# Finer-grained waits and reordered matmuls on the tensor engine around the PEER query projection and the first key scores

A Trainium2 kernel in raw Bass, reviewed for correctness before it was run.

## The reference

~~~python
import math
import jax, jax.numpy as jnp
from jax import lax
import numpy as np
D_MODEL = 1024
BATCH = 1
SEQ = 512
DEPTH = 1
N_MEM = 256
HEAD_DIM = 64
SSD_HEADS = 6
SSD_WIDTH = SSD_HEADS * HEAD_DIM
SSD_GROUPS = 2
SSD_STATE = 64
SSD_CONV = 4
SSD_CHUNK = 128
SSD_CONV_CH = SSD_WIDTH + 2 * SSD_GROUPS * SSD_STATE
SB_HEADS = 6
SB_WIDTH = SB_HEADS * HEAD_DIM
SB_BLOCK = 128
MEM_HEADS = 4
MEM_WIDTH = MEM_HEADS * HEAD_DIM
D_MIX = SSD_WIDTH + SB_WIDTH + MEM_WIDTH
IN_SPLITS = [SSD_WIDTH, SSD_CONV_CH, SSD_HEADS, SB_WIDTH, SB_WIDTH, SB_WIDTH, MEM_WIDTH]
D_IN = sum(IN_SPLITS)
PEER_HEADS = 8
PEER_NKEYS = 128
PEER_EXPERTS = PEER_NKEYS * PEER_NKEYS
PEER_DKEY = 128
PEER_TOPK = 16
PEER_BLOCK = 128
EPS = 1e-6
kernel_name = "hymba_ssd_stickbreak_peer_trunk"
def rmsnorm(x, g):
    xf = x.astype(jnp.float32)
    y = xf * lax.rsqrt(jnp.mean(xf * xf, axis=-1, keepdims=True) + EPS)
    return (y * g.astype(jnp.float32)).astype(x.dtype)
def causal_depthwise_conv(x, w, b):
    k_w, ch = w.shape
    y = lax.conv_general_dilated(
        x, w.astype(x.dtype)[:, None, :], window_strides=(1,), padding=[(k_w - 1, 0)],
        dimension_numbers=("NWC", "WIO", "NWC"), feature_group_count=ch)
    return y + b.astype(x.dtype)
def ssd_scan(xh, dt, a, bm, cm):
    bsz, seqlen, nh, hp = xh.shape
    ns = bm.shape[-1]
    q = SSD_CHUNK
    nc = seqlen // q
    xdt = (xh * dt[..., None]).reshape(bsz, nc, q, nh, hp)
    adt = (dt * a).reshape(bsz, nc, q, nh)
    bm = bm.reshape(bsz, nc, q, nh, ns)
    cm = cm.reshape(bsz, nc, q, nh, ns)
    a_cs = jnp.cumsum(adt, axis=2)
    seg = a_cs[:, :, :, None, :] - a_cs[:, :, None, :, :]
    causal = jnp.tril(jnp.ones((q, q), dtype=bool))[None, None, :, :, None]
    lmat = jnp.exp(jnp.where(causal, seg, -jnp.inf))
    y_diag = jnp.einsum("bclhn,bcshn,bclsh,bcshp->bclhp", cm, bm, lmat, xdt)
    decay_s = jnp.exp(a_cs[:, :, -1:, :] - a_cs)
    states = jnp.einsum("bclhn,bclh,bclhp->bchpn", bm, decay_s, xdt)
    chunk_decay = jnp.exp(a_cs[:, :, -1, :])
    def step(h, inp):
        s_c, d_c = inp
        return h * d_c[:, :, None, None] + s_c, h
    h0 = jnp.zeros((bsz, nh, hp, ns), dtype=jnp.float32)
    _, h_in = lax.scan(step, h0, (jnp.swapaxes(states, 0, 1), jnp.swapaxes(chunk_decay, 0, 1)))
    h_in = jnp.swapaxes(h_in, 0, 1)
    y_off = jnp.einsum("bclhn,bchpn,bclh->bclhp", cm, h_in, jnp.exp(a_cs))
    return (y_diag + y_off).reshape(bsz, seqlen, nh, hp)
def ssd_mixer(u_z, u_xbc, u_dt, conv_w, conv_b, dt_bias, a_log, d_skip, norm_g):
    bsz, seqlen, _ = u_z.shape
    xbc = jax.nn.silu(causal_depthwise_conv(u_xbc, conv_w, conv_b))
    xs, bs, cs = jnp.split(xbc, [SSD_WIDTH, SSD_WIDTH + SSD_GROUPS * SSD_STATE], axis=-1)
    rep = SSD_HEADS // SSD_GROUPS
    xh = xs.reshape(bsz, seqlen, SSD_HEADS, HEAD_DIM).astype(jnp.float32)
    bm = jnp.repeat(bs.reshape(bsz, seqlen, SSD_GROUPS, SSD_STATE), rep, axis=2).astype(jnp.float32)
    cm = jnp.repeat(cs.reshape(bsz, seqlen, SSD_GROUPS, SSD_STATE), rep, axis=2).astype(jnp.float32)
    dt = jax.nn.softplus(u_dt.astype(jnp.float32) + dt_bias.astype(jnp.float32))
    a = -jnp.exp(a_log.astype(jnp.float32))
    y = ssd_scan(xh, dt, a, bm, cm) + xh * d_skip.astype(jnp.float32)[:, None]
    y = y.reshape(bsz, seqlen, SSD_WIDTH)
    return rmsnorm(y * jax.nn.silu(u_z.astype(jnp.float32)), norm_g)
def stick_breaking_attention(q, k, v):
    bsz, seqlen, nh, dh = q.shape
    q = jnp.transpose(q, (0, 2, 1, 3))
    k = jnp.transpose(k, (0, 2, 1, 3))
    v = jnp.transpose(v, (0, 2, 1, 3))
    scale = dh ** -0.5
    outs = []
    for i in range(seqlen // SB_BLOCK):
        start = i * SB_BLOCK
        end = start + SB_BLOCK
        qb = q[:, :, start:end]
        kp = k[:, :, :end]
        vp = v[:, :, :end]
        z = jnp.einsum("bhqd,bhkd->bhqk", qb, kp).astype(jnp.float32) * scale
        strict = jnp.arange(end)[None, :] < jnp.arange(start, end)[:, None]
        log_beta = jax.nn.log_sigmoid(z)
        log_keep = jnp.where(strict, jax.nn.log_sigmoid(-z), 0.0)
        suffix = lax.cumsum(log_keep, axis=3, reverse=True) - log_keep
        w = jnp.where(strict, jnp.exp(log_beta + suffix), 0.0)
        outs.append(jnp.einsum("bhqk,bhkd->bhqd", w.astype(vp.dtype), vp))
    out = jnp.concatenate(outs, axis=2)
    return jnp.transpose(out, (0, 2, 1, 3)).reshape(bsz, seqlen, nh * dh)
def memory_cross_attention(q, mk, mv, qg, kg):
    bsz, seqlen, nh, dh = q.shape
    q = rmsnorm(q, qg)
    mk = rmsnorm(mk, kg)
    s = jnp.einsum("bshd,bmhd->bhsm", q, mk).astype(jnp.float32) * (dh ** -0.5)
    p = jax.nn.softmax(s, axis=-1)
    o = jnp.einsum("bhsm,bmhd->bshd", p.astype(mv.dtype), mv)
    return o.reshape(bsz, seqlen, nh * dh)
def peer_ffn(h, wq, keys, u_tab, v_tab):
    bsz, seqlen, d = h.shape
    t = bsz * seqlen
    hf = h.reshape(t, d)
    q = (hf @ wq).reshape(t, PEER_HEADS, 2, PEER_DKEY // 2)
    scores = jnp.einsum("thcd,hcnd->thcn", q, keys).astype(jnp.float32)
    s_top, i_top = lax.top_k(scores, PEER_TOPK)
    cand = s_top[:, :, 0, :, None] + s_top[:, :, 1, None, :]
    cand_idx = i_top[:, :, 0, :, None] * PEER_NKEYS + i_top[:, :, 1, None, :]
    best, pos = lax.top_k(cand.reshape(t, PEER_HEADS, PEER_TOPK * PEER_TOPK), PEER_TOPK)
    eidx = jnp.take_along_axis(cand_idx.reshape(t, PEER_HEADS, PEER_TOPK * PEER_TOPK), pos, axis=-1)
    gates = jax.nn.softmax(best, axis=-1)
    def block(args):
        xb, ib, gb = args
        act = jax.nn.gelu(jnp.einsum("thkd,td->thk", u_tab[ib], xb).astype(jnp.float32), approximate=False)
        w = (gb * act).astype(xb.dtype)
        return jnp.einsum("thk,thkd->td", w, v_tab[ib])
    nb = t // PEER_BLOCK
    out = lax.map(block, (hf.reshape(nb, PEER_BLOCK, d),
                          eidx.reshape(nb, PEER_BLOCK, PEER_HEADS, PEER_TOPK),
                          gates.reshape(nb, PEER_BLOCK, PEER_HEADS, PEER_TOPK)))
    return out.reshape(bsz, seqlen, d)
def setup_inputs(seed: int = 0) -> dict:
    key = jax.random.key(seed)
    ks = jax.random.split(key, 24)
    f32 = jnp.float32
    L = DEPTH
    def nrm(k, shape, scale):
        return jax.random.normal(k, shape, dtype=f32) * scale
    def gain(k, shape):
        return 1.0 + 0.05 * jax.random.normal(k, shape, dtype=f32)
    dt0 = jnp.exp(jax.random.uniform(ks[5], (L, SSD_HEADS), dtype=f32,
                                     minval=math.log(1e-3), maxval=math.log(1e-1)))
    dt_bias = dt0 + jnp.log(-jnp.expm1(-dt0))
    a_log = jnp.log(jax.random.uniform(ks[6], (L, SSD_HEADS), dtype=f32, minval=1.0, maxval=16.0))
    return {
        "x": nrm(ks[0], (BATCH, SEQ, D_MODEL), 1.0),
        "mem": nrm(ks[1], (BATCH, N_MEM, D_MODEL), 1.0),
        "norm1_g": gain(ks[2], (L, D_MODEL)),
        "w_in": nrm(ks[3], (L, D_MODEL, D_IN), D_MODEL ** -0.5),
        "conv_w": nrm(ks[4], (L, SSD_CONV, SSD_CONV_CH), SSD_CONV ** -0.5),
        "conv_b": nrm(ks[7], (L, SSD_CONV_CH), 0.02),
        "dt_bias": dt_bias,
        "a_log": a_log,
        "d_skip": gain(ks[8], (L, SSD_HEADS)),
        "ssd_norm_g": gain(ks[9], (L, SSD_WIDTH)),
        "sb_out_g": gain(ks[10], (L, SB_WIDTH)),
        "mem_norm_g": gain(ks[11], (L, D_MODEL)),
        "w_mem_kv": nrm(ks[12], (L, D_MODEL, 2 * MEM_WIDTH), D_MODEL ** -0.5),
        "mq_norm_g": gain(ks[13], (L, HEAD_DIM)),
        "mk_norm_g": gain(ks[14], (L, HEAD_DIM)),
        "mem_out_g": gain(ks[15], (L, MEM_WIDTH)),
        "w_out": nrm(ks[16], (L, D_MIX, D_MODEL), D_MIX ** -0.5),
        "norm2_g": gain(ks[17], (L, D_MODEL)),
        "peer_wq": nrm(ks[18], (L, D_MODEL, PEER_HEADS * PEER_DKEY), D_MODEL ** -0.5),
        "peer_keys": nrm(ks[19], (L, PEER_HEADS, 2, PEER_NKEYS, PEER_DKEY // 2), (PEER_DKEY // 2) ** -0.5),
        "peer_u": nrm(ks[20], (L, PEER_EXPERTS, D_MODEL), D_MODEL ** -0.5),
        "peer_v": nrm(ks[21], (L, PEER_EXPERTS, D_MODEL), PEER_HEADS ** -0.5),
    }
def reference(x, mem, norm1_g, w_in, conv_w, conv_b, dt_bias, a_log, d_skip, ssd_norm_g,
              sb_out_g, mem_norm_g, w_mem_kv, mq_norm_g, mk_norm_g, mem_out_g, w_out,
              norm2_g, peer_wq, peer_keys, peer_u, peer_v):
    bsz, seqlen, _ = x.shape
    split_pts = list(np.cumsum(IN_SPLITS)[:-1])
    for l in range(DEPTH):
        h = rmsnorm(x, norm1_g[l])
        proj = h @ w_in[l]
        u_z, u_xbc, u_dt, q_sb, k_sb, v_sb, q_mem = jnp.split(proj, split_pts, axis=-1)
        y_ssd = ssd_mixer(u_z, u_xbc, u_dt, conv_w[l], conv_b[l], dt_bias[l], a_log[l],
                          d_skip[l], ssd_norm_g[l])
        hs = (bsz, seqlen, SB_HEADS, HEAD_DIM)
        y_sb = stick_breaking_attention(q_sb.reshape(hs), k_sb.reshape(hs), v_sb.reshape(hs))
        y_sb = rmsnorm(y_sb, sb_out_g[l])
        mem_kv = rmsnorm(mem, mem_norm_g[l]) @ w_mem_kv[l]
        mk, mv = jnp.split(mem_kv, 2, axis=-1)
        mhs = (bsz, N_MEM, MEM_HEADS, HEAD_DIM)
        y_mem = memory_cross_attention(q_mem.reshape(bsz, seqlen, MEM_HEADS, HEAD_DIM),
                                       mk.reshape(mhs), mv.reshape(mhs), mq_norm_g[l], mk_norm_g[l])
        y_mem = rmsnorm(y_mem, mem_out_g[l])
        y = jnp.concatenate([y_ssd.astype(x.dtype), y_sb.astype(x.dtype), y_mem.astype(x.dtype)], axis=-1) @ w_out[l]
        x = x + y.astype(x.dtype)
        h2 = rmsnorm(x, norm2_g[l])
        x = x + peer_ffn(h2, peer_wq[l], peer_keys[l], peer_u[l], peer_v[l]).astype(x.dtype)
    return x
_drawn_inputs = setup_inputs
def setup_inputs(seed=0):
    import zlib
    import numpy as np
    out = dict(_drawn_inputs(seed))
    spreads = {}
    factors = {'conv_b': 3.287}
    for name, (base, spread) in spreads.items():
        noise = np.random.default_rng([zlib.crc32(name.encode()), seed]).standard_normal(out[name].shape)
        drawn = base * np.exp(spread * noise) if base else spread * noise
        out[name] = __import__('jax').numpy.asarray(drawn.astype(out[name].dtype))
    for name, factor in factors.items():
        out[name] = (out[name] * factor).astype(out[name].dtype)
    return out
~~~

## The kernel before

This version passed the check below.

Parts that the change does not touch are left out, as marked.

~~~python
from contextlib import ExitStack
import numpy as np
import concourse.bass as bass
from concourse import mybir
F32 = mybir.dt.float32
F32R = mybir.dt.float32r
U32 = mybir.dt.uint32
ALU = mybir.AluOpType
ACT = mybir.ActivationFunctionType
AX = mybir.AxisListType
P = 128
D = 1024
DC = D // P
T = 512
NT = T // P
M = 256
MT = M // P
HD = 64
SSD_H, SSD_G, CONV = 6, 2, 4
HPG = SSD_H // SSD_G
SSD_W = SSD_H * HD
CONV_CH = SSD_W + 2 * SSD_G * HD
SC, CC = SSD_W // P, CONV_CH // P
SB_H, SB_W = 6, 384
MEM_H, MEM_W = 4, 256
EPS = 1e-6
PH = 8
NK = 128
TOPK = 16
HK = PH * TOPK
NE = NK * NK
TG = P
TD = T - TG
DT = TD // P
NEG = -3.0e38
CHUNKS = ([("xbc", SSD_W + P * i) for i in range(CC)]
# ... lines 37 to 41 left out
CHUNK_OF, LAST_USE = {}, []
# ... lines 43 to 46 left out
DT_COL, V_COL = SSD_W + CONV_CH, SSD_W + CONV_CH + SSD_H + 2 * SB_W
VD = SB_W + SSD_H
SPLIT = [n for n, (kind, _) in enumerate(CHUNKS) if n >= 2 and kind in ("xbc", "q", "k", "z", "qm")]
RING = 8
T0_BANKS, TURN_BANKS = (5, 6), (7, 0)
PASSES = NK // 4
UR = 8
ROUTE_AT = [0, 0, 36, 72]
ROUTE_U, ROUTE_DOTS = 18, 8
HOT_AT = [20, 56, 92]
REST_AT = 108
EARLY_DOTS = 4
SPLIT_HEADS = 2
WQ_EARLY = 3
WIDE, NARROW = [4, 5, 5, 4, 5], [3, 4, 4, 3, 4]
TICK_WORK = 4 * WIDE + [6] + NARROW + [0] + NARROW + [0, 3, 2, 9, 9, 10, 2, 10, 9, 9]
TICKS = len(TICK_WORK)
PAIR_AT = [sum(TOPK // (b + 1) for b in range(a)) for a in range(TOPK)]
PAIRS = PAIR_AT[-1] + 1
SOFT_TICK = 33
AHEAD = 2
FIRST_DOWN = 113
CHUNK_T = 32
CPT = P // CHUNK_T
CHUNKS_G = TD // CHUNK_T
# ... lines 72 to 75 left out
SOFT_AT = [lowered_at(t, SOFT_TICK) + 1 for t in range(NT)]
LAST_U = [0, 4, 8, 14, 20, PASSES]
SB_N = 1280
SB_AT = (0, 512, 1024, 896)
SB_PART = {"A": slice(0, 512), "B": slice(512, 1024), "C": slice(1024, 1280)}
SB_KEYS = {"A": (0,), "B": (1, 3), "C": (2,)}
STEPS = [("ssd", 0, 0), ("mem", 0, 0), ("sv", 2, 0), ("st", 0, 0), ("mem", 0, 1), ("ssd", 0, 1), ("mem", 0, 2),
# ... lines 83 to 87 left out
def step_jobs(kind, c, t):
    if kind == "ssd":
        return [f"{a}{t}" for a in ("tr", "cb", "dec", "segA", "segB", "ea") if not (a == "ea" and t == 0)]
    if kind == "st":
        return [f"st{t}"] if t < NT - 1 else []
# ... lines 93 to 99 left out
PROJ = [("Z", 0), "q1", "k1", "q2", ("K", 0), "k2", ("K", 1), "z0", ("V", 0), ("Z", 1), "z1", "z2", "qm0", ("K", 2), "qm1",
        ("K", 3), "ssqm", "mk0", ("V", 1), ("Z", 2), "mk1", "rowm", "mv0", "mv1", ("K", 4), "mkss0", "mkss1", "qmss", ("K", 5)]
JOBS = (["xbc0", "xbc1", "xbc2", "ssqx", "xbc3", "rowx", "xbc4"] + [f"v{t}" for t in range(NT)] + ["q0", "k0"]
# ... lines 103 to 105 left out
JOB = {name: n for n, name in enumerate(JOBS)}
def trunk(nc, xT_d, x_d, memT_d, wch_d, wv_d, par_d, dtb_d, alog_d, g2row_d, wout_d, wq_d, keys_d,
          uT_d, u_d, v_d, out_d):
    gates_d = nc.dram_tensor("gates_scratch", [P, CHUNKS_G, NK, CHUNK_T], F32).ap()
    acts_d = nc.dram_tensor("acts_scratch", [NK, P, TD], F32).ap()
    x1_d = nc.dram_tensor("x1_scratch", [P, NT, D], F32).ap()
    ctx = ExitStack()
    with ctx:
        def sem(name):
            return ctx.enter_context(nc.semaphore(name))
        def sb(name, shape, dt=F32, where=ctx):
            return where.enter_context(nc.sbuf_tensor(name, shape, dt))
        psum = ctx.enter_context(nc.psum_tensor("psum", [P, 8, 512], F32))
        def at(kib, name, shape, dt=F32):
            with ExitStack() as place:
                if kib:
                    place.enter_context(nc.sbuf_tensor(f"below_{name}", [P, int(kib * 256)], F32))
                return place.enter_context(nc.sbuf_tensor(name, shape, dt))
# ... lines 124 to 168 left out
        pq0, h2T0 = at(9, "pq0", [P, PH, P]), at(180, "h2T0", [P, DC, P])
        hhi, hlo = at(127, "hhi", [P, DC, TD], F32R), at(139, "hlo", [P, DC, TD], F32R)
        urow = [at(151 + 4 * k if k < 6 else 195 + 4 * (k - 6), f"urow{k}", [P, D])[:] for k in range(UR)]
        pqT, act_s = at(45, "pqT", [P, PH, TD]), at(57, "act_s", [P, 4, TD])
# ... lines 173 to 226 left out
        def _(sp):
# ... lines 228 to 278 left out
            for i in range(NK - 4):
# ... lines 280 to 286 left out
                k, now = divmod(i - FIRST_DOWN, 3)
                if now == 0 and 0 <= k < 4:
                    if k == 0:
                        sp.wait_ge(s["g_full"], 16 * DT + 2)
# ... lines 291 to 300 left out
            def turn(q, last):
                for r in range(8):
                    if last and r >= 4:
                        return
                    k = r % 4
# ... lines 306 to 309 left out
                    load_a(k, 8 * q + (r + 4))
                    if k == 3 and not last:
                        load_g(r // 4, 2 * q + (r // 4 + 2))
            for n, (a, b) in enumerate(zip(LAST_U, LAST_U[1:])):
# ... lines 314 to 317 left out
                with sp.Fori(a // 2, min(b, PASSES - 2) // 2) as q:
                    turn(q, False)
            turn(PASSES // 2 - 1, True)
            sp.dma_start(x1b, x1_d).then_inc(s["x_in"], 16)
# ... lines 322 to 388 left out
        def _(pe):
# ... lines 390 to 416 left out
            def channels(name, n, rhs, width):
                if n in SPLIT:
# ... lines 419 to 421 left out
                    for c in range(DC):
                        mm(o, bhi[i % 4][:, c, :], xhi[:, c, :], c == 0, False)
                        mm(o, bhi[i % 4][:, c, :], xlo[:, c, :], False, False)
                    pe.wait_ge(s["blo_ready"], i + 1)
                    for c in range(DC):
                        last = mm(o, wringlo[:, n % RING, c, :], xhi[:, c, :], False, c == DC - 1)
                    done(last, name)
                    return
# ... lines 430 to 444 left out
            def x_tokens(t):
                o = job(f"v{t}")[:, 0:VD]
                pe.wait_ge(s["vwlo_ready"], 1)
                for l_, r_ in ((xhi, vwhi), (xlo, vwhi), (xhi, vwlo)):
                    for c in range(DC):
                        last = mm(o, l_[:, c, t * P:(t + 1) * P], r_[:, c, :], l_ is xhi and r_ is vwhi and c == 0,
                                  r_ is vwlo and c == DC - 1)
                done(last, f"v{t}")
            def x_channels(kind, i):
# ... lines 454 to 465 left out
            def logits(c):
# ... lines 467 to 469 left out
                for p in SB_PART:
                    both = [job(f"sz{2 * c + e}{p}") for e in range(2)]
                    a = 0
                    for j in SB_KEYS[p]:
                        n = T - j * P
                        for e in range(2):
                            r_ = slice(HD * e, HD * (e + 1))
                            mm(both[e][:, a:a + n], kT[r_, c, j * P:(j + 1) * P], qT[r_, c, j * P:T], True, False)
                        for e in range(2):
                            last = mm(both[e][:, a:a + P], identr[:], maskr[:], False, True)
                            if j == SB_KEYS[p][-1]:
                                done(last, f"sz{2 * c + e}{p}")
                        a += n
            def kept(h):
                pe.wait_ge(s["nklo_ready"], h + 1)
                def twice(o, a, n, which, b, first, last):
                    mm(o[:, a:a + n], which[:], nkhi[:, b:b + n], first, False)
                    return mm(o[:, a:a + n], which[:], nklo[:, b:b + n], False, last)
                o = job(f"sk{h}A")
                twice(o, 0, 512, from_onr, 0, True, False)
                twice(o, 128, 384, onesr, 512, False, False)
                twice(o, 256, 256, onesr, 1024, False, False)
                done(twice(o, 384, 128, onesr, 896, False, True), f"sk{h}A")
                o = job(f"sk{h}B")
                twice(o, 0, 512, from_onr, 512, True, False)
                twice(o, 128, 256, onesr, 1024, False, False)
                done(twice(o, 256, 128, onesr, 896, False, True), f"sk{h}B")
                o = job(f"sk{h}C")
                twice(o, 0, 256, from_onr, 1024, True, False)
                done(twice(o, 128, 128, onesr, 896, False, True), f"sk{h}C")
            def values(c):
                o = job(f"sv{c}")
# ... lines 502 to 585 left out
            def new_state(t):
                if t < NT - 1:
                    o = job(f"st{t}")
                    pe.wait_ge(s["xdd_ready"], t + 1)
                    for g in range(SSD_G):
                        last = mm(o[HD * g:HD * (g + 1), 0:HPG * HD], xn[:, t, SSD_W + HD * g:SSD_W + HD * (g + 1)],
                                  xdd[:, HPG * g:HPG * (g + 1), :])
                    done(last, f"st{t}")
            def memory(c, t):
                if t < NT:
                    o = job(f"sc{c}{t}")
                    for e in range(2):
                        r_ = slice(HD * e, HD * (e + 1))
                        last = mm(o[:, e * M:(e + 1) * M], qmT[r_, c, t * P:(t + 1) * P], mkT[r_, c, :])
                        if e == 0:
                            other_rows(last)
                    done(last, f"sc{c}{t}")
                for u in turned_at(t):
                    n = NT * c + u
                    o = job(f"pT{c}{u}")
                    pe.wait_ge(s["pn_ready"], n + 1)
                    for e in range(2):
                        for m in range(MT):
                            last = nc.tensor.transpose(o[:, (2 * e + m) * P:(2 * e + m + 1) * P],
                                                       pr[n % 3][:, e, m * P:(m + 1) * P], ident[:])
                    done(last, f"pT{c}{u}")
            def mem_values(c):
                o = job(f"ym{c}")
                freed(pe, f"pT{c}{NT - 1}")
                for m in range(MT):
                    for e in range(2):
                        last = mm(o[HD * e:HD * (e + 1), :], mvrow[:, m, HD * (2 * c + e):HD * (2 * c + e + 1)],
                                  pT[:, e, m, :], m == 0, m == MT - 1)
                done(last, f"ym{c}")
            pe.wait_ge(s["silu_done"], CC)
            pe.wait_ge(s["mem_scaled"], DC + 2)
            freed(pe, f"mv{MT - 1}")
            def sum_heads():
                o = job("sbss")
                for i in range(SC):
                    pe.wait_ge(s["sqs_ready"], i + 1)
                    last = mm(o, ones[:], sqs[:, i, :], i == 0, i == SC - 1)
                done(last, "sbss")
            def mixed(i):
                if i == 0:
                    pe.wait_ge(s["m_ready"], NT)
                    pe.wait_ge(s["cdec_ready"], NT - 1)
                    freed(pe, f"st{NT - 2}")
                o = job(f"y{i}")
                pair = [(2 * i + e, HD * e) for e in range(2)]
                for t in range(NT):
                    for h, a in pair:
                        last = mm(o[a:a + HD, t * P:(t + 1) * P], xn[:, t, HD * h:HD * (h + 1)], lm[:, t, h, :], True, t == 0)
                    for h, a in pair if t else ():
                        r_ = slice(HD * (h // HPG), HD * (h // HPG + 1))
                        last = mm(o[a:a + HD, t * P:(t + 1) * P], state[r_, t, h % HPG, :], cdec[r_, t, h % HPG, :], False, True)
                done(last, f"y{i}")
            for kind, c, t in STEPS:
                if kind == "ssd":
                    ssd(t)
                elif kind == "st":
                    new_state(t)
                elif kind == "mem":
                    memory(c, t)
                elif kind == "ym":
                    mem_values(c)
                elif kind == "sv":
                    values(c)
                elif kind == "sn":
                    sum_heads()
                elif kind == "y":
                    mixed(c)
            o = job("ssqym")
            for i in range(2):
                pe.wait_ge(s["sqym_ready"], i + 1)
                last = mm(o, ones[:], sq[:, i, :], i == 0, i == 1)
            done(last, "ssqym")
            o = job("ssqy")
            for i in range(SC):
                pe.wait_ge(s["sqy_ready"], i + 1)
                last = mm(o, ones[:], cin[:, i, 0:T], i == 0, i == SC - 1)
            done(last, "ssqy")
            def all_freed(b):
                pe.wait_ge(job_free[b], len([n for n in range(len(JOBS)) if n % 8 == b]))
            def t0_bank(e):
                if e >= 2:
                    pe.wait_ge(s["t0_free"], e - 1)
                return psum[:, T0_BANKS[e % 2], :]
            order = (3, 4, 5, 6, 7, 0, 1, 2)
            def project(n, channels_):
                t, half = divmod(n, 2)
                o = t0_bank(n) if n < 2 else psum[:, 1 + (n - 2) % 4, :]
                if n >= 6:
                    pe.wait_ge(s["x1_ready"], n - 3)
                for c in channels_:
                    if n < 2 and c == 6:
                        pe.wait_ge(s["ymem_ready"], 2)
                    if n < 2 and c == 0:
                        pe.wait_ge(s["ymix_ready"], SC)
                    last = mm(o, ymix[:, c, t * P:(t + 1) * P], wout[:, c, half * 512:(half + 1) * 512],
                              c == order[0], c == order[-1])
                if channels_[-1] == order[-1]:
                    last.then_inc(s["o_full"], 1)
            def turn0(half):
                pe.wait_ge(s["h2row_ready"], 1)
                o = t0_bank(2 + half)
                for i in range(4):
                    c = 4 * half + i
                    last = nc.tensor.transpose(o[:, i * P:(i + 1) * P], h2row[:, 0, c * P:(c + 1) * P], ident[:])
                last.then_inc(s["h2t0_full"], 1)
            def queries0(part):
                o = t0_bank(4 + part)
                if part == 0:
                    pe.wait_ge(s["t0_free"], 4)
                    pe.wait_ge(s["wq_in"], 16)
                for h in range(4 * part, 4 * part + 4):
                    for c in range(DC):
                        last = mm(o[:, (h % 4) * P:(h % 4 + 1) * P], wq[:, c, h * P:(h + 1) * P],
                                  h2T0[:, c, :], c == 0, c == DC - 1)
                last.then_inc(s["pq0_full"], 1)
            def key_scores0(half):
                both = [t0_bank(6 + 2 * half + c) for c in range(2)]
                if half == 0:
                    pe.wait_ge(s["tables_in"], 32)
                for h in range(4 * half, 4 * half + 4):
                    for c in range(2):
                        r_ = slice(HD * c, HD * (c + 1))
                        last = mm(both[c][:, (h % 4) * P:(h % 4 + 1) * P], pq0[r_, h, :], keysT[r_, h, :])
                        if h % 4 == 3:
                            last.then_inc(s["sco_full"], 1)
            def turn(t):
                pe.wait_ge(s["h2row_ready"], t + 1)
                for half in range(2):
                    m = 2 * (t - 1) + half
                    if m >= 2:
                        pe.wait_ge(s["hlo_ready"], m - 1)
                    for i in range(4):
                        c = 4 * half + i
                        last = nc.tensor.transpose(psum[:, TURN_BANKS[half], i * P:(i + 1) * P],
                                                   h2row[:, 1, c * P:(c + 1) * P], ident[:])
                    last.then_inc(s["h2t_full"], 1)
            pe.wait_ge(s["wout_in"], 16)
            pe.wait_ge(s["sbmix_ready"], SC)
            all_freed(T0_BANKS[0])
            project(0, order[:3])
            all_freed(T0_BANKS[1])
            project(1, order[:3])
            project(0, order[3:])
            project(1, order[3:])
            for b in range(8):
                if b not in T0_BANKS:
                    all_freed(b)
            project(2, order)
            turn0(0)
            turn0(1)
            queries0(0)
            queries0(1)
            project(3, order[:1])
            key_scores0(0)
            project(3, order[1:3])
            key_scores0(1)
            project(3, order[3:])
            project(4, order)
            project(5, order)
            turn(1)
            project(6, order)
            turn(2)
            project(7, order)
            def queries_high(h, columns):
                out, hi = psum[:, 4 + h % 4, columns], wq_parts(h)[0]
                pe.wait_ge(s["wqhi_ready"], h + 1)
                for c in range(DC):
                    mm(out, hi[:, c, :], hhi[:, c, columns], c == 0, False)
                    mm(out, hi[:, c, :], hlo[:, c, columns], False, False)
            def queries_low(h, columns):
                out, lo = psum[:, 4 + h % 4, columns], wq_parts(h)[1]
                pe.wait_ge(s["wqlo_ready"], h + 1)
                for c in range(DC):
                    last = mm(out, lo[:, c, :], hhi[:, c, columns], False, c == DC - 1)
                return last
            first_two, third = slice(0, 2 * P), slice(2 * P, TD)
            pe.wait_ge(s["hlo_ready"], 4)
            pe.wait_ge(s["x1_ready"], 6)
            pe.wait_ge(s["t0_free"], 10)
            queries_high(0, first_two)
            queries_low(0, first_two)
            queries_high(1, first_two)
            turn(3)
            queries_low(1, first_two)
            pe.wait_ge(s["x1_ready"], 2 * NT)
            def key_scores(t):
                pe.wait_ge(s["sco_ready"], 4 * t)
                if t > 1:
                    pe.wait_ge(s["g_free"], 16 * (t - 2) + 2)
                for h in range(PH):
                    for c in range(2):
                        r_ = slice(HD * c, HD * (c + 1))
                        last = mm(psum[:, 4 + 2 * c + h // 4, (h % 4) * P:(h % 4 + 1) * P],
                                  pqT[r_, h, (t - 1) * P:t * P], keysT[r_, h, :])
                        if h % 4 == 3:
                            last.then_inc(s["sco_full"], 1)
            def up(k, i):
                pe.wait_ge(s["uhi_ready"], i + 1)
                pe.wait_ge(s["act_ready"], i + 1)
                out = psum[:, k % 2, 0:TD]
                for c in range(DC):
                    mm(out, uhi[:, k, c, :], hhi[:, c, :], c == 0, False)
                    mm(out, uhi[:, k, c, :], hlo[:, c, :], False, False)
                pe.wait_ge(s["u_split"], i + 1)
                for c in range(DC):
                    last = mm(out, ulo[:, k, c, :], hhi[:, c, :], False, c == DC - 1)
                last.then_inc(s["p1_done"], 1)
            def turned(tt):
                pe.wait_ge(s["routed_ready"], tt + 2)
                if tt:
                    pe.wait_ge(s["rT_ready"], tt)
                for i in range(3):
                    last = nc.tensor.transpose(psum[:, 2, i * P:(i + 1) * P], routed[:, i, :], ident[:])
                last.then_inc(s["rT_full"], 1)
            def gates(tt, q, n):
                k, a = n % 2, HOT_AT[tt] // 4
                step = 4 * q + (16 * tt - 4 * a + n + 1)
                pe.wait_ge(s["hot_compared"], 8 * q + 2 * (16 * tt - 4 * a + n + 1))
                pe.wait_ge(s["hotB_ready"], step)
                pe.wait_ge(s["g_free"], step)
                for i in range(8):
                    last = mm(psum[:, 4 + 2 * k + i // 4, (i % 4) * P:(i % 4 + 1) * P], hotB[:, k, i, :], hotA[:, k, i, :])
                last.then_inc(s["g_full"], 1)
            def ups(a, b):
                if a // 4 < b // 4:
                    with pe.Fori(a // 4, b // 4) as q:
                        for k in range(4):
                            up(k, 4 * q + k)
                for i in range(b // 4 * 4, b):
                    up(i % 4, i)
            pe.sem_inc(s["g_full"], 2)
            pe.sem_inc(s["p1_done"], 4)
            pe.wait_ge(s["hlo_ready"], 6)
            for h in range(PH):
                if h >= 4:
                    pe.wait_ge(s["pq_ready"], h - 3)
                columns = third if h < SPLIT_HEADS else slice(0, TD)
                queries_high(h, columns)
                queries_low(h, columns).then_inc(s["pq_full"], 1)
            pe.wait_ge(s["pq_ready"], PH)
            key_scores(1)
            for t in range(1, NT):
                a, h = ROUTE_AT[t], HOT_AT[t - 1]
                if t < NT - 1:
                    ups(a, h - 4)
                    key_scores(t + 1)
                    ups(h - 4, h - 2)
                else:
                    ups(a, h - 2)
                turned(t - 1)
                up((h - 2) % 4, h - 2)
                up((h - 1) % 4, h - 1)
                pe.wait_ge(s["sco_ready"], 4 * min(t + 2, NT))
                with pe.Fori(h // 4, h // 4 + 4) as q:
                    for k in range(4):
                        gates(t - 1, q, k)
                        up(k, 4 * q + k)
            ups(REST_AT, NK - 4)
            pe.wait_ge(s["g_free"], 16 * DT + 2)
            pe.wait_ge(s["zero_ready"], 1)
            for b in range(2, 8):
                mm(psum[:, b, :], zr[:, 0:P], zr[:])
            pe.sem_inc(s["p2_done"], 4)
            def down(k, i):
                pe.wait_ge(s["v_split"], i + 1)
                pe.wait_ge(s["w_ready"], i + 5)
                for t in range(DT):
                    for l_, r_ in ((whi, vhi), (whi, vlo), (wlo, vhi)):
                        for half in range(2):
                            last = nc.tensor.matmul(psum[:, 2 + 2 * t + half, :], l_[:, k, t * P:(t + 1) * P],
                                                    r_[:, k, half * 512:(half + 1) * 512], start=False, stop=True,
                                                    skip_group_check=True)
                    last.then_inc(s["p2_done" if t == DT - 1 else "tile_done"], 1)
            for n, (a, b) in enumerate(zip(LAST_U, LAST_U[1:])):
                if n < 4:
                    up(n, NK - 4 + n)
                with pe.Fori(a, b) as q:
                    for k in range(4):
                        down(k, 4 * q + k)
        @block.scalar
        def _(act):
            a_ = nc.scalar.activation
            link = chain(act, s["achain"])
            def exp_ln_tables():
                act.preload_act_table_set("natural_log_exp_and_others")
            def upper_chunks(*which):
                for i in which:
                    n = SPLIT[i]
                    act.wait_ge(w_in[n % RING], 16 * (n // RING + 1))
                    if i >= 4:
                        full(act, LAST_USE[SPLIT[i - 4]])
                    a_(bhi[i % 4], wring[:, n % RING], ACT.Copy).then_inc(s["bhi_ready"], 1)
            exp_ln_tables()
            for c in range(DC):
                act.wait_ge(s["xg_ready"], c + 1)
                a_(xhi[:, c, :], xg[:, c, :], ACT.Copy).then_inc(s["xhi_ready"], 1)
            for c in range(DC):
                act.wait_ge(s["head_in" if c < 2 else f"xT_in{c // 2 * 2}"], 32 if c < 2 else 16)
                if c >= 2:
                    act.wait_ge(s["sq_used"], c - 1)
                a_(sq[:, c % 2, :], xT[:, c, :], ACT.Square).then_inc(s["sq_ready"], 1)
            upper_chunks(0, 1)
            act.wait_ge(s["wv_in"], 16)
            act.wait_ge(s["sq_ready"], DC)
            a_(vwhi[:], wv[:], ACT.Copy).then_inc(s["vwhi_ready"], 1)
            upper_chunks(2, 3)
            act.wait_ge(s["consts"], 1)
            full(act, "ssqx")
            link(a_(rsB[:], bank("ssqx"), ACT.Ln, scale=1.0 / D, bias=eps[:, 0:1]))
            free(a_(rsB[:], rsB[:], ACT.Exp, scale=-0.5), "ssqx")
            full(act, "rowx")
            free(a_(rowr[:, 0:NT], bank("rowx")[:, 0:NT], ACT.Copy), "rowx")
            def x_tokens(t):
                full(act, f"v{t}")
                if t == 0:
                    freed(act, "rowx")
                o = bank(f"v{t}")
                a_(vrow[:, t, :], o[:, 0:SB_W], ACT.Copy, scale=rowr[:, t:t + 1]).then_inc(s["vrow_ready"], 1)
                act.wait_ge(s["vrow_ready"], t + 1)
                free(a_(dts[:, 0, t, :], o[:, SB_W:VD], ACT.Copy, scale=rowr[:, t:t + 1]), f"v{t}")
            upper_chunks(4, 5, 6)
            for t in range(NT):
                x_tokens(t)
            act.wait_ge(s["wdt_in"], 32)
            a_(alog[:], alog[:], ACT.Exp).then_inc(s["dtp"], 1)
            act.wait_ge(s["dt_ready"], 1)
            link(a_(dts[:, 2], dts[:, 1], ACT.Exp, scale=-1.0))
            a_(dts[:, 2], dts[:, 2], ACT.Ln, bias=1.0).then_inc(s["dtp"], 1)
            for i in range(CC):
                act.wait_ge(s["conv_ready"], i + 1)
                a_(xcT[:, i, :], xcT[:, i, :], ACT.Silu).then_inc(s["silu_done"], 1)
            exp_ln_tables()
            for out, in_, scale in ((from_onr, from_on, 1.0), (onesr, ones, 1.0), (identr, ident, 1.0),
                                    (maskr, from_on, -2.0 ** 30)):
                a_(out[:], in_[:], ACT.Copy, scale=scale).then_inc(s["sb_consts"], 1)
            def front(c):
                if c:
                    full(act, f"sv{c - 1}")
                    act.wait_ge(s["nklo_ready"], 2 * c)
                for p, cols in SB_PART.items():
                    for e in range(2):
                        name = f"sz{2 * c + e}{p}"
                        full(act, name)
                        o = bank(name)[:, 0:cols.stop - cols.start]
                        a_(zs[:, e, cols], o, ACT.Copy, scale=HD ** -0.5).then_inc(s["zs_ready"], 1)
                        free(a_(nk[:, e, cols], o, ACT.Abs, scale=HD ** -0.5), name)
                for e in range(2):
                    for p in SB_PART:
                        freed(act, f"sz{2 * c + e}{p}")
                    link(a_(nk[:, e, :], nk[:, e, :], ACT.Exp, scale=-1.0))
                    a_(nk[:, e, :], nk[:, e, :], ACT.Ln, bias=1.0).then_inc(s["lk_ready"], 1)
            def upper_nk(h):
                act.wait_ge(s["nk_ready"], h + 1)
                if h:
                    full(act, f"sk{h - 1}C")
                a_(nkhi[:], nk[:, h % 2, :], ACT.Copy).then_inc(s["nkhi_ready"], 1)
            def weights(h):
                for p in SB_PART:
                    freed(act, f"sk{h}{p}")
                a_(zs[:, h % 2, :], zs[:, h % 2, :], ACT.Exp).then_inc(s["sb_w"], 1)
            upper_chunks(7, 8)
            front(0)
            upper_nk(0)
            upper_chunks(9, 10)
            upper_nk(1)
            weights(0)
            upper_chunks(11, 12)
            weights(1)
            act.wait_ge(s["memT_in"], 16)
            full(act, "ssqx")
            for c in range(DC):
                a_(sqm[c], memT[:, c, :], ACT.Square).then_inc(s["memsq_ready"], 1)
            upper_chunks(13)
            front(1)
            upper_nk(2)
            upper_nk(3)
            weights(2)
            weights(3)
            full(act, "ssqm")
            link(a_(rmB[:], bank("ssqm")[:, 0:M], ACT.Ln, scale=1.0 / D, bias=eps[:, 0:1]))
            free(a_(rmB[:], rmB[:], ACT.Exp, scale=-0.5), "ssqm")
            front(2)
            for i in range(2):
                freed(act, f"qm{i}")
                a_(qsq[:, i, :], qmT[:, i, :], ACT.Square).then_inc(s["heads_squared"], 1)
            upper_nk(4)
            for i in range(2):
                freed(act, f"mk{i}")
                a_(mksq[:, i, :], mkT[:, i, :], ACT.Square).then_inc(s["heads_squared"], 1)
            full(act, "rowm")
            free(a_(rowr[:, 4:4 + MT], bank("rowm")[:, 0:MT], ACT.Copy), "rowm")
            for t in range(MT):
                full(act, f"mv{t}")
                if t == 0:
                    freed(act, "rowm")
# ... lines 986 to 1052 left out
            for kind, c, t in STEPS:
# ... lines 1054 to 1064 left out
                elif kind == "zs":
                    gates_silu()
                elif kind == "y" and c == 0:
                    square_head_pair(2)
                elif kind == "y":
# ... lines 1070 to 1088 left out
            def turned0(half):
                act.wait_ge(s["h2t0_full"], half + 1)
                a_(h2T0[:, 4 * half:4 * half + 4, :], t0_bank(2 + half).rearrange("p (c l) -> p c l", c=4),
                   ACT.Copy).then_inc(s["t0_free"], 1)
            def queries0(part):
                act.wait_ge(s["pq0_full"], part + 1)
                a_(pq0[:, 4 * part:4 * part + 4, :], t0_bank(4 + part).rearrange("p (h l) -> p h l", h=4),
                   ACT.Copy).then_inc(s["t0_free"], 1)
            def key_scores0(i):
# ... lines 1098 to 1103 left out
            def upper_h2(m):
                t, half = 1 + m // 2, m % 2
                act.wait_ge(s["h2t_full"], m + 1)
                a_(hhi[:, 4 * half:4 * half + 4, (t - 1) * P:t * P], psum[:, TURN_BANKS[half], :].rearrange("p (c l) -> p c l", c=4),
                   ACT.Copy).then_inc(s["hhi_ready"], 1)
            def upper_wq(h):
                if h >= WQ_EARLY + 2:
# ... lines 1111 to 1116 left out
            for h in range(WQ_EARLY):
                upper_wq(h)
            for part in range(2):
                queries0(part)
            for i in range(4):
                key_scores0(i)
# ... lines 1123 to 1167 left out
            def stage_gates(n):
                k, c = n % 2, n // 4
                act.wait_ge(s["g_full"], n + 3)
                if n % 4 == 0 and c >= 2:
                    act.wait_ge(gate_stored[c % 2], 16 * (c // 2))
                by_key = psum[:, 4 + 2 * k:6 + 2 * k, :].rearrange("p b (t i) -> p i (b t)", t=4)
                a_(stage[c % 2][:, :, 8 * (n % 4):8 * (n % 4) + 8], by_key, ACT.Copy).then_inc(s["g_free"], 1)
            for h in range(PH):
                act.wait_ge(s["pq_full"], h + 1)
                a_(pqT[:, h, :], psum[:, 4 + h % 4, 0:TD], ACT.Copy).then_inc(s["pq_ready"], 1)
                if WQ_EARLY + 2 <= h + 2 < PH:
                    upper_wq(h + 2)
# ... lines 1180 to 1225 left out
        def _(dve):
# ... lines 1227 to 1473 left out
            def lower_h2(m):
                t, half = 1 + m // 2, m % 2
                dve.wait_ge(s["hhi_ready"], m + 1)
                part = slice(4 * half, 4 * half + 4), slice((t - 1) * P, t * P)
                v.tensor_tensor(hlo[:, part[0], part[1]], psum[:, TURN_BANKS[half], :].rearrange("p (c l) -> p c l", c=4),
                                hhi[:, part[0], part[1]].bitcast(F32), ALU.subtract).then_inc(s["hlo_ready"], 1)
            def lower_wq(h):
                dve.wait_ge(s["wqhi_ready"], h + 1)
                hi, lo = wq_parts(h)
                v.tensor_tensor(lo, wq[:, :, h * P:(h + 1) * P], hi.bitcast(F32), ALU.subtract).then_inc(s["wqlo_ready"], 1)
            def lower_u(k, i):
                dve.wait_ge(s["uhi_ready"], i + 1)
# ... lines 1486 to 1657 left out
            def down(q):
                for r in range(UR):
                    k, i = r % 4, UR * q + r
                    if not (isinstance(q, int) and i == NK - 1):
                        weights((k + 1) % 4, i + 1, 2 * q + (r + 1) // 4 + 1, (r + 1) // 4 % 2, q + (r + 1) // 8 + 1)
                    dve.wait_ge(s["vhi_ready"], i + 1)
# ... lines 1664 to 1690 left out
_NAMES = ["xT", "x", "memT", "chunks", "wv", "par", "dtb", "alog", "g2row", "wout", "wq", "keys", "uT", "u", "v"]
def kernel(x, mem, norm1_g, w_in, conv_w, conv_b, dt_bias, a_log, d_skip, ssd_norm_g, sb_out_g, mem_norm_g,
# ... lines 1693 to 1702 left out
    data = {
# ... lines 1704 to 1706 left out
        "par": np.concatenate([
# ... lines 1708 to 1710 left out
            by_channel(f(mem_out_g)), by_channel(np.tile(f(mq_norm_g), 2)), by_channel(np.tile(f(mk_norm_g), 2)), pad], axis=1),
# ... lines 1712 to 1716 left out
    }
    nc = bacc.Bacc("TRN2", target_bir_lowering=False, num_devices=1)
    arrays, args = {}, []
    for name in _NAMES:
        a = np.ascontiguousarray(data[name])
        arrays[f"in_{name}"] = a
        args.append(nc.dram_tensor(f"in_{name}", a.shape, mybir.dt.from_np(a.dtype), kind="ExternalInput").ap())
    args.append(nc.dram_tensor("out_0", (T, D), F32, kind="ExternalOutput").ap())
# ... lines 1725 to 1728 left out
~~~

## The change

The change fills idle tensor-engine time between the output projection and the PEER routing. One slice of `project(3, …)` now runs ahead of `queries0`. The split-precision query product runs all its `hhi` terms before its `hlo` terms, so the last token tile can start once the high parts exist. The first `key_scores` call starts its lower four heads when seven query heads have been copied out, and waits for the eighth only before the upper four.

~~~diff
--- before.py
+++ after.py
@@ -737,11 +737,11 @@
                     all_freed(b)
             project(2, order)
             turn0(0)
             turn0(1)
+            project(3, order[:1])
             queries0(0)
             queries0(1)
-            project(3, order[:1])
             key_scores0(0)
             project(3, order[1:3])
             key_scores0(1)
             project(3, order[3:])
@@ -753,11 +753,13 @@
             project(7, order)
             def queries_high(h, columns):
                 out, hi = psum[:, 4 + h % 4, columns], wq_parts(h)[0]
                 pe.wait_ge(s["wqhi_ready"], h + 1)
-                for c in range(DC):
-                    mm(out, hi[:, c, :], hhi[:, c, columns], c == 0, False)
-                    mm(out, hi[:, c, :], hlo[:, c, columns], False, False)
+                for part, ready in ((hhi, "hhi_ready"), (hlo, "hlo_ready")):
+                    if columns == third and h == 0:
+                        pe.wait_ge(s[ready], 6)
+                    for c in range(DC):
+                        mm(out, hi[:, c, :], part[:, c, columns], part is hhi and c == 0, False)
             def queries_low(h, columns):
                 out, lo = psum[:, 4 + h % 4, columns], wq_parts(h)[1]
                 pe.wait_ge(s["wqlo_ready"], h + 1)
                 for c in range(DC):
@@ -777,8 +779,10 @@
                 pe.wait_ge(s["sco_ready"], 4 * t)
                 if t > 1:
                     pe.wait_ge(s["g_free"], 16 * (t - 2) + 2)
                 for h in range(PH):
+                    if t == 1:
+                        pe.wait_ge(s["pq_ready"], PH - 1 + h // 4)
                     for c in range(2):
                         r_ = slice(HD * c, HD * (c + 1))
                         last = mm(psum[:, 4 + 2 * c + h // 4, (h % 4) * P:(h % 4 + 1) * P],
                                   pqT[r_, h, (t - 1) * P:t * P], keysT[r_, h, :])
@@ -819,16 +823,14 @@
                 for i in range(b // 4 * 4, b):
                     up(i % 4, i)
             pe.sem_inc(s["g_full"], 2)
             pe.sem_inc(s["p1_done"], 4)
-            pe.wait_ge(s["hlo_ready"], 6)
             for h in range(PH):
                 if h >= 4:
                     pe.wait_ge(s["pq_ready"], h - 3)
                 columns = third if h < SPLIT_HEADS else slice(0, TD)
                 queries_high(h, columns)
                 queries_low(h, columns).then_inc(s["pq_full"], 1)
-            pe.wait_ge(s["pq_ready"], PH)
             key_scores(1)
             for t in range(1, NT):
                 a, h = ROUTE_AT[t], HOT_AT[t - 1]
                 if t < NT - 1:
~~~

## The check

The check is the build for the chip, then a run in the instruction-level simulator with its race detector on. The run must end, and the outputs must be finite and agree with the reference within bounds. The ways it can end:

A. it passes
B. a data race: two accesses to the same memory (SBUF, PSUM or DRAM) that nothing orders, a PSUM bank conflict among them
C. a semaphore race: a wait that different increments can meet, or an increment or clear that is not ordered with a wait and can change what the wait sees
D. deadlock or hang: instructions wait on each other for ever, whether the build finds the cycle, the simulator stops, or the run times out
E. NaN or inf turns up in an output or on the way
F. wrong values: finite, but they differ from the reference by more than the check allows
G. a read of memory that was never written or still holds another tile's data, or an access out of bounds
H. the build refuses the kernel: no space, an operand or instruction that the hardware rules do not allow, or a check of the builder such as low-precision accumulation
I. the chip stops the program with an error

## The review, before the run

**Bank reuse in `key_scores(1)`.** This is the riskiest edit. The full `pe.wait_ge(s["pq_ready"], PH)` is replaced by `PH - 1 + h // 4`, which is 7 for heads 0–3 and 8 for heads 4–7.
- The scalar engine copies query head h out of bank `4 + h % 4`, in order, one increment each. The last occupants of banks 4, 5, 6 and 7 are heads 4, 5, 6 and 7.
- `key_scores` writes bank `4 + 2 * c + h // 4`. Heads 0–3 therefore write banks 4 and 6, and heads 4–7 write banks 5 and 7.
- Bank 6 needs head 6 copied, which is count 7. Bank 7 needs head 7 copied, which is count 8. Both thresholds are exactly sufficient.
- While heads 0–3 are scored, the scalar engine may still read bank 7 and write `pqT[:, 7, :]`. The tensor engine is then in banks 4 and 6 and reads `pqT` heads 0–3, so nothing overlaps.
- Head 7 of `pqT` is read only after count 8.

**`sco_full`.** Increments still come at `h % 4 == 3`, in the order bank 4, 6, 5, 7. A consumer may now see the first two earlier, but those banks are finished by then. The other banks are announced only by the later pair.

**Later calls.** `key_scores(2)` and `key_scores(3)` skip the new wait. The tensor engine has already passed count 8 in program order.

**`hhi` and `hlo` for the third tile.** The wait on `hlo_ready` 6 moves inside `queries_high`, under `columns == third and h == 0`.
- Slice comparison is by value. `third` is (256, 384), `first_two` is (0, 256) and the full range is (0, 384), so the branch fires in one call only, once for each part.
- `hhi_ready` is raised only by `upper_h2(m)` and reaches 6 at m = 5. Indices 4 and 5 cover both channel halves of columns 256–383.
- The `hlo` terms follow a wait for 6 on `hlo_ready`.
- The `first_two` calls remain behind `pe.wait_ge(s["hlo_ready"], 4)`. Each `hlo` increment follows its `hhi` increment.
- Head 1 and later heads inherit the waits by program order.

**Turn banks.** The old wait also protected banks 7 and 0, which `lower_h2` reads. Between the two new waits, only bank 4 is written. Head 3 (bank 7) and `up` (bank 0) come after the `hlo_ready` wait, so no bank is shared with the vector engine's reads.

**Accumulation flags.** The start flag is `part is hhi and c == 0`, once per group. `queries_low` still closes the group. For heads 0 and 1 the second start in the bank clears only the status bits, as the Trainium skill's page "PSUM — Partial Sum Buffer" states. The finished `first_two` columns keep their data, as before.

**Moved `project(3, order[:1])`.** It writes bank 2, already covered by `all_freed(b)`. Its inputs are ordered by `wout_in`, `sbmix_ready` and the waits in `project(0)` and `project(1)`. `turn0`, `queries0` and `key_scores0` use banks 5 and 6, so the open group in bank 2 is undisturbed. The remaining slices follow in the same channel order, and `o_full` still rises only at the last one.

**Deadlock.** `hhi_ready` 6 needs `h2t_full` 6, which `turn(3)` raises earlier in the same stream. `pq_ready` 8 needs `pq_full` 8, raised before `key_scores(1)`. The scalar loop that raises `pq_ready` shows no wait on new scores. `sco_ready` 4 comes from tile 0, whose scores were issued earlier.

**Semaphore races.** `hhi_ready`, `hlo_ready` and `pq_ready` each show one producer engine, incrementing in order. Repeated waits for 7 and then 8 are monotone.

**Shapes and build rules.** Operand slices and dtypes are the same as before. `third` is bound before `queries_high` is first called.

**Numerics.** Only the order of the fp32 additions changes: the large terms accumulate first and the corrections after. The difference is at rounding level. A near-tie in the top-k could flip, but the low-ranked gate involved is small and the old order had the same exposure.

The place deserving least trust is the partial `pq_ready` threshold. It holds with no slack.

A 93%, B 2.5%, C 0.5%, D 1%, E 0.3%, F 1.5%, G 0.5%, H 0.5%, I 0.2%

Forecast: A

## The result

The version passed the check.

## An earlier try

An earlier version of this change failed with a data race:

~~~text
PsumBankConflict: PSUM bank conflict (core 0): PE WRITE(psum) and the earlier Activation READ(psum) both use PSUM bank 6, partitions 0-31, and nothing orders them: the earlier instruction is Activation instruction #241 and engine PE is only synchronized with Activation instructions through #238. Two engines may not access one 2048-byte PSUM bank within the same 32-partition quadrant at the same time, reads included and whether or not their bytes overlap (here partitions 0-127 on Activation and 0-127 on PE): the bank is one single-ported RAM per partition and the hardware does not arbitrate. On trn2 the NEFF runs to completion and NRT reports TRAINIUM_NC_ERROR_TYPE_PSUM_COLLISION (NRT_EXEC_COMPLETED_WITH_ERR, code 1004), a colliding read can return corrupted data and a colliding Activation or DVE write is mostly dropped; measured for every pairing of a PE write, an Activation read or write and a DVE read or write in one block, clean across quadrants and across banks. Order the two with a semaphore wait, or put them on different banks. (neuron-cc's scheduler fences such pairs, in a pass concourse does not run; Tile serializes the accesses to each PSUM bank.)
[cut]
~~~

From that version to this one:

~~~diff
--- before.py
+++ after.py
@@ -775,19 +775,19 @@
             turn(3)
             queries_low(1, first_two)
             pe.wait_ge(s["x1_ready"], 2 * NT)
             def key_scores(t):
                 pe.wait_ge(s["sco_ready"], 4 * t)
                 if t > 1:
                     pe.wait_ge(s["g_free"], 16 * (t - 2) + 2)
                 for h in range(PH):
                     if t == 1:
-                        pe.wait_ge(s["pq_ready"], max(h + 1, PH // 2 + 1 + h // 4 * 3))
+                        pe.wait_ge(s["pq_ready"], PH - 1 + h // 4)
                     for c in range(2):
                         r_ = slice(HD * c, HD * (c + 1))
                         last = mm(psum[:, 4 + 2 * c + h // 4, (h % 4) * P:(h % 4 + 1) * P],
                                   pqT[r_, h, (t - 1) * P:t * P], keysT[r_, h, :])
                         if h % 4 == 3:
                             last.then_inc(s["sco_full"], 1)
             def up(k, i):
                 pe.wait_ge(s["uhi_ready"], i + 1)
                 pe.wait_ge(s["act_ready"], i + 1)
~~~

## Which parts matter

Each of these was run through the same check:

- the change without its part at lines 757 to 759 (from `for c in range(DC):`) of the kernel before: read memory that it had not written, or went out of bounds ("RuntimeError: Attempt to read data for sbuf tensor hlo (id: 170) accessed memory that's potentially conflicting with /   - cin (line 123, ")
- the change without its part at lines 781 to 781 (from `for c in range(2):`) of the kernel before: failed with a data race ("PsumBankConflict: PSUM bank conflict (core 0): PE WRITE(psum) and the earlier Activation READ(psum) both use PSUM bank 6, partitions 0-31, and nothing orders them: the earlier instruction is Activation instruction #241 and engine PE is only synchronized with Activation instructions through #238. Two engines may not access one 2048-byte PSUM bank within the same 32-partition quadrant at the same time, reads included and whether or not their bytes overlap (here partitions 0-127 on Activation and 0-127 on PE): the bank is one single-ported RAM per partition")
- the change without its part at lines 823 to 823 (from `pe.wait_ge(s["hlo_ready"], 6)`) of the kernel before: passed the check

## Why

**The bank hand-over into `key_scores(1)` decides this version.** The scalar engine empties query head h with `a_(pqT[:, h, :], psum[:, 4 + h % 4, 0:TD], ACT.Copy).then_inc(s["pq_ready"], 1)`, in head order. Count n therefore means that heads 0 to n-1 have left their banks. Heads 4, 5, 6 and 7 are the last occupants of banks 4, 5, 6 and 7.

The score matmuls write `psum[:, 4 + 2 * c + h // 4, …]`. Score heads 0–3 go to banks 4 and 6, and score heads 4–7 go to banks 5 and 7.
- The first half must wait until query head 6 has been copied, which is count 7.
- The second half must wait until query head 7 has been copied, which is count 8.

`PH - 1 + h // 4` gives exactly 7 and 8.

The earlier try wrote `max(h + 1, PH // 2 + 1 + h // 4 * 3)`, which is 5 for heads 0–3 and 8 for heads 4–7. Five covers bank 4 and every `pqT` head that the first half reads. It does not cover bank 6, which the `c = 1` matmul of head 0 already writes. The tool reported precisely that: a tensor-engine write and a scalar-engine read, both on bank 6, with nothing ordering them.

Leaving the new wait out altogether gave the same report, with the same instruction numbers. So against this conflict the value 5 bought nothing over no wait. A likely reason is that `queries_high(7)` waits for `wqhi_ready` 8. The scalar loop calls `upper_wq(7)` after it has copied head 5, which would already order banks 4 and 5. The body of `upper_wq` is partly left out, so this stays an inference.

**The third token tile in `queries_high`.** `upper_h2` and `lower_h2` fill `hhi` and `hlo` for columns 256–383 at m = 4 and 5, so count 6 on each semaphore means the tile is complete. `if columns == third and h == 0:` puts one wait before the `hhi` matmuls and one before the `hlo` matmuls. Later heads inherit both by program order.

With that part left out and the old wait still deleted, the run failed on a read of `hlo`, over bytes the tool ties to `cin`. With the old `pe.wait_ge(s["hlo_ready"], 6)` kept beside the new waits, the check passed. That wait had become redundant, and deleting it only lets the `hhi` half start sooner.

**The turn banks.** `turn(3)` uses banks 7 and 0. Between the two new waits, the tensor engine writes only bank 4. Head 3 (bank 7) and the first `up` (bank 0) come after `hlo_ready` has reached 6.

**The moved `project(3, order[:1])`.** Its bank is `1 + (3 - 2) % 4`, bank 2. `all_freed(b)` has already covered bank 2, and `turn0`, `queries0` and `key_scores0` stay on banks 5 and 6. Its accumulation stays open meanwhile, and nothing else starts a group in that bank.

**Accumulation order.** The start flag `part is hhi and c == 0` is true once per group, and `queries_low` still carries the stop. The reordered fp32 sums stayed within the bounds.

**Not settled.** A threshold of 6 for heads 0–3 was not run; by the count it leaves head 6, and so bank 6, unordered. A value below 8 for heads 4–7 was not run on its own, and the run without the wait had already stopped on bank 6. The `hhi_ready` wait was not removed on its own, and the move of `project(3, …)` was not isolated. The speed gained is not shown.

## On a chip

The check requires accesses to one bank and quadrant by two engines to be ordered, and the Trainium skill's page on PSUM says a same-bank, same-quadrant overlap on trn2 ends in an error status and can return wrong data, so the 7 and 8 thresholds matter equally there. Whether the chip's rounding of the `F32R` products keeps every top-k choice the same was not run, and nothing shown settles it.

## The review in hindsight

The forecast was right, and the deciding step was tying both sides to banks: "Bank 6 needs head 6 copied, which is count 7. Bank 7 needs head 7 copied, which is count 8." It looked past the `pqT` heads being read to the banks being written. That is the distinction the earlier try missed with its count of 5.

The remark that the partial `pq_ready` threshold "holds with no slack" named the place where the earlier try had failed. The run without the new wait failed there too.

The treatment of `hhi` and `hlo` was also right: the run without the waits in `queries_high` failed on `hlo`. The review could have added that `wqhi_ready` probably orders the tensor engine past head 5's copy already, which would leave banks 6 and 7 as the ones the new wait really guards.

## What to carry to other kernels

When a single wait for all of a stage is split into smaller waits, work out each new count from the buffers the next stage overwrites as well as from the data it reads. Write down the last occupant of every bank in the new writer's order; the threshold must be no smaller than the largest count that any bank touched, or any data read, needs. Check too that the semaphore is raised in a known order, since otherwise a partial count does not name which buffers are free. When a wait is moved deeper into a function, check that it still precedes the first use of each tensor and each bank it guarded, because a run here without the moved wait read `hlo` before it was valid.
